# A change to a kernel

A Trainium2 kernel in raw Bass. Each change is traced through the code before it is run; then its result is given, and at the end why.

## The inputs

From the reference program:

~~~python
D_MODEL = 1024
BATCH = 1
SEQ = 256
DEPTH = 2
GRID_W = 64
CTX_LEN = 256
N_MIXERS = 2
N_POOL_LAYERS = (DEPTH + 1) // 2
N_DELTA_LAYERS = DEPTH // 2
NORM_EPS = 1e-6
POOL_WINDOWS = (2, 4, 8, 16)
N_POOL_GROUPS = 4
POOL_GROUP = D_MODEL // N_POOL_GROUPS
DN_HEADS = 8
DN_HEAD_DIM = D_MODEL // DN_HEADS
DN_CONV = 5
DN_CHUNK = 64
PEER_HEADS = 8
PEER_KEY_DIM = 256
PEER_N_KEYS = 128
PEER_N_EXPERTS = PEER_N_KEYS ** 2
PEER_TOPK = 16
PEER_BLOCK = 128
kernel_name = "hybrid_pool_deltanet_peer_dit"
_drawn_inputs = setup_inputs
def setup_inputs(seed: int = 0) -> dict:
    key = jax.random.key(seed)
    ks = jax.random.split(key, 24)
    D = D_MODEL
    f32 = jnp.float32
    nrm = lambda k, shape, s: jax.random.normal(k, shape, f32) * s
    dt = jnp.exp(jax.random.uniform(ks[13], (N_DELTA_LAYERS, 2, DN_HEADS), f32,
                                    minval=float(np.log(1e-3)), maxval=float(np.log(1e-1))))
    return {
        "x": nrm(ks[0], (BATCH, SEQ, D), 1.0),
        "c": nrm(ks[1], (BATCH, D), 1.0),
        "ctx": nrm(ks[2], (BATCH, CTX_LEN, D), 1.0),
        "c_ctx": nrm(ks[3], (D,), 1.0),
        "mod_w": nrm(ks[4], (DEPTH, D, 6 * D), 0.5 * D ** -0.5),
        "mod_b": nrm(ks[5], (DEPTH, 6 * D), 0.02),
        "norm1_g": 1.0 + nrm(ks[6], (DEPTH, D), 0.02),
        "norm2_g": 1.0 + nrm(ks[7], (DEPTH, D), 0.02),
        "pool_w": nrm(ks[8], (N_POOL_LAYERS, N_POOL_GROUPS, POOL_GROUP, POOL_GROUP), POOL_GROUP ** -0.5),
        "pool_scale": 1.0 + nrm(ks[9], (N_POOL_LAYERS, D), 0.1),
        "dn_w_in": nrm(ks[10], (N_DELTA_LAYERS, D, 4 * D + 4 * DN_HEADS), D ** -0.5),
        "dn_conv_w": nrm(ks[11], (N_DELTA_LAYERS, DN_CONV, 3 * D), DN_CONV ** -0.5),
        "dn_a_log": jnp.log(jax.random.uniform(ks[12], (N_DELTA_LAYERS, 2, DN_HEADS), f32, minval=1.0, maxval=16.0)),
        "dn_dt_bias": dt + jnp.log(-jnp.expm1(-dt)),
        "dn_norm_g": 1.0 + nrm(ks[14], (N_DELTA_LAYERS, DN_HEAD_DIM), 0.02),
        "dn_w_out": nrm(ks[15], (N_DELTA_LAYERS, D, D), D ** -0.5),
        "peer_wq": nrm(ks[16], (DEPTH, D, PEER_HEADS * PEER_KEY_DIM), D ** -0.5),
        "peer_keys": nrm(ks[17], (DEPTH, PEER_HEADS, 2, PEER_N_KEYS, PEER_KEY_DIM // 2), (PEER_KEY_DIM // 2) ** -0.5),
        "peer_u": nrm(ks[18], (DEPTH, PEER_N_EXPERTS, D), D ** -0.5),
        "peer_v": nrm(ks[19], (DEPTH, PEER_N_EXPERTS, D), 0.5),
        "final_g": 1.0 + nrm(ks[20], (D,), 0.02),
    }
def setup_inputs(seed=0):
    import zlib
    import numpy as np
    out = dict(_drawn_inputs(seed))
    spreads = {}
    factors = {'ctx': 3.055,
     'c_ctx': 4.378,
     'norm1_g': 4.146,
     'norm2_g': 3.287,
     'dn_norm_g': 8.0,
     'final_g': 2.952}
    for name, (base, spread) in spreads.items():
        noise = np.random.default_rng([zlib.crc32(name.encode()), seed]).standard_normal(out[name].shape)
        drawn = base * np.exp(spread * noise) if base else spread * noise
        out[name] = __import__('jax').numpy.asarray(drawn.astype(out[name].dtype))
    for name, factor in factors.items():
        out[name] = (out[name] * factor).astype(out[name].dtype)
    return out
~~~

## The kernel

This version passes the check below. Parts that the changes do not touch are left out, as marked.

~~~python
from contextlib import ExitStack
import numpy as np
import concourse.bass as bass
import concourse.mybir as mybir
F32 = mybir.dt.float32
F32R = mybir.dt.float32r
BF16 = mybir.dt.bfloat16
U32 = mybir.dt.uint32
I32 = mybir.dt.int32
ACT = mybir.ActivationFunctionType
ALU = mybir.AluOpType
AX = mybir.AxisListType
P = 128
D = 1024
NC = D // P
T = 256
DEPTH = 2
# ... lines 18 to 21 left out
HEADS = 8
TOPK = 16
NKEYS = 128
NT = T // P
NQ = 2 * HEADS
NE = NKEYS
NMOD = 6 * NC
MOD_RING = 8
GRP = 512
# ... lines 31 to 37 stand in the diff
AHEAD = 2
# ... lines 39 to 56 left out
NORM_PICK = (96, 22)
# ... lines 58 to 67 stand in the diff
    return 38 + KV_STEP * j
def build(nc, a, out):
    ctx = ExitStack()
    with ctx:
        def sb(name, shape, dt=F32):
            return ctx.enter_context(nc.sbuf_tensor(name, shape, dt))
        def sem(name):
            return ctx.enter_context(nc.semaphore(name))
# ... lines 76 to 80 left out
        h_hi = sb("h_hi", [P, NC, T], F32R)
        h_lo = sb("h_lo", [P, NC, T], F32R)
        hi_all, lo_all = (sb(x, [P, RING, NC, P], F32R) for x in ("hi", "lo"))
        hi, lo = ([x[:, i] for i in range(RING)] for x in (hi_all, lo_all))
        mods = sb("mods", [P, DEPTH, NMOD, 2])
        ident = sb("ident", [P, P])
        iota = sb("iota", [P, NCAND])
        cols = sb("cols", [P, 5])
        eps, one, eps_q, inv_d, w_q = (cols[:, i:i + 1] for i in range(5))
# ... lines 90 to 93 left out
        mark = sb("mark", [P, 16])
# ... lines 95 to 98 left out
        flat = buf[:, :, :].rearrange("p b t -> p (b t)")
        def region(block, shape, dt=F32):
            n = int(np.prod(shape))
            if dt == BF16:
                n //= 2
            v = flat[:, block * T:block * T + n]
            if dt != F32:
                v = v.bitcast(dt)
            names = "abc"[:len(shape)]
            if len(shape) > 1:
                v = v.rearrange(f"p ({' '.join(names)}) -> p {' '.join(names)}",
                                **{c: s for c, s in zip(names[1:], shape[1:])})
            return v
# ... lines 112 to 118 left out
        res = [region(0, (NC, T)), region(116, (NC, T))]
        sq = region(84, (NC, T))
        hn = region(92, (NC, T))
        nrm = region(100, (NC, T))
# ... lines 123 to 134 left out
        norm_sq = [sq, sq, x_pool, region(16, (NC, T))]
# ... lines 136 to 138 left out
        norm_std = [std, std, region(31, (T,)), region(29, (T,))]
# ... lines 140 to 146 stand in the diff
                names = "abcd"[:len(shape)]
# ... lines 148 to 150 left out
        cw = in_g4(40, 5, 3 * HEADS)
        w_ab = in_g4(160, NC, 4 * HEADS)
        ab_c = in_g4(416, 3, 4 * HEADS)
        glog = in_g4(512, 4, 4 * HEADS)
# ... lines 155 to 158 left out
        CH = P // 2
        NV = 2 * HEADS
        state = [at(29696 + 1024 * d, HEADS, P) for d in range(2)]
# ... lines 162 to 196 left out
        c_WT = lo_f[:, 1024:3072].rearrange("p (c d h i) -> p c d h i", c=2, d=2, h=HEADS)
        c_UM = at(2048, 2, HEADS, P)
        c_KG = at(20480, 2, HEADS, P)
# ... lines 200 to 224 left out
        ytok = region(16, (NT, D))
        sq_c = hn_c = region(16, (NC, T))
# ... lines 227 to 232 left out
        late_tiles = [region(b, (D,)) for b in (64, 68, 72, 76, 88, 124)]
        late_sums = region(110, (MOD_TILES[1],))
        c_late = region(112, (D,))
# ... lines 236 to 238 left out
        pY = ctx.enter_context(nc.psum_tensor("pY", [P, 4, 512], F32))
        pS_pair = ctx.enter_context(nc.psum_tensor("pS", [P, 2, 512], F32))
        pG_pair = ctx.enter_context(nc.psum_tensor("pG", [P, 2, 512], F32))
        pS = [pS_pair[:, i] for i in range(2)]
        pG = [pG_pair[:, i] for i in range(2)]
# ... lines 244 to 258 stand in the diff
        q_weight = w_q[:, :].to_broadcast([P, P])
# ... lines 260 to 263 left out
        evacuated = sem("evacuated")
# ... lines 265 to 281 left out
        mod_in = [sem(f"mod_in{i}") for i in range(MOD_RING)]
# ... lines 283 to 290 left out
        mod_tile_used = sem("mod_tile_used")
        dve = sem("dve")
        squares = sem("squares")
        squares_folded = sem("squares_folded")
        squares_summed = sem("squares_summed")
        mean_sq = sem("mean_sq")
        std_ready = sem("std_ready")
        normed = sem("normed")
        pool_mm = sem("pool_mm")
        res_ready = sem("res_ready")
        h_split = sem("h_split")
        h_hi_ready = sem("h_hi_ready")
# ... lines 303 to 308 left out
        fin_ready = sem("fin_ready")
        y_tok = sem("y_tok")
        y_chan = sem("y_chan")
# ... lines 312 to 325 left out
        c_up = pS_pair[:, :, :].rearrange("p a b -> p (a b)")
# ... lines 327 to 334 left out
        c_late_up = sem("c_late_up")
        ab_mm = sem("ab_mm")
        tap_first = sem("tap_first")
# ... lines 338 to 368 left out
        kg = sem("kg")
# ... lines 370 to 372 left out
        e_sb = sem("e_sb")
# ... lines 374 to 376 left out
        u_mm = sem("u_mm")
        u_sb = sem("u_sb")
        ws_mm = sem("ws_mm")
        vn = sem("vn")
        ds_mm = sem("ds_mm")
        s_upd = sem("s_upd")
# ... lines 383 to 389 left out
        o_scaled = sem("o_scaled")
# ... lines 391 to 396 stand in the diff
        K2 = KD + NKV + NIN + NC
        E2 = 2 * NQ
# ... lines 399 to 403 left out
            def loop(self, i, per):
                self.base, self.i, self.per, self.start = self.n, i, per, self.n
            def end(self, trips):
                assert self.n - self.base == self.per, (self.n - self.base, self.per)
                self.n, self.base = self.base + self.per * trips, None
            def link(self, ins):
                self.mark(ins)
                self.wait()
            def mark(self, ins):
                self.n += 1
                ins.then_inc(self.s, 1)
            def wait_but_one(self):
                self.eng.wait_ge(self.s, (self.n if self.base is None else self.i * self.per + self.n) - 1)
            def wait(self):
                self.eng.wait_ge(self.s, self.n if self.base is None else self.i * self.per + self.n)
        @block.sync
        def _(sp):
# ... lines 421 to 441 left out
            def stream(k0, d0, n_blocks):
                with sp.Fori(0, n_blocks // RING) as n:
                    for j in range(RING):
# ... lines 445 to 456 stand in the diff
            def stream_conv():
# ... lines 458 to 470 stand in the diff
                loads += [(q_pick(j - RING - AHEAD) + 2, 1, j) for j in range(RING + AHEAD, NQ + RING)]
                loads += [(X_ADDS[3] + 1, 1, j) for j in range(AHEAD, RING + AHEAD)]
# ... lines 473 to 479 left out
                        sp.dma_start(mod_tile, a["mod_tiles"][k]).then_inc(mod_tile_in, 16)
# ... lines 481 to 495 left out
        def _(act):
            s = nc.scalar
            tables = [0]
            def preload(func):
                s.activation(table[:, tables[0] % 10:tables[0] % 10 + 1], eps[:, :], func)
                tables[0] += 1
            act.wait_ge(ready, 3)
            act.wait_ge(cvec_in, 16)
# ... lines 504 to 511 stand in the diff
                if k == 1 or k > 3:
                    act.wait_ge(normed, (1, None, None, k, k, k, 8)[k - 1])
                s.activation(norm_std[k] if k < 4 else std_c if k == 4 else std, norm_bank(k), ACT.Sqrt,
                             bias=eps[:, :]).then_inc(std_ready, 1)
            def split_hi(n, k0, j):
                k = RING * n + (k0 + j) if n is not None else k0 + j
                slot = (k0 + j) % RING
                rounds = (k0 + j) // RING + 1
                act.wait_ge(raw_in[slot], (n + rounds) * 16 if n is not None else 16 * rounds)
                act.wait_ge(block_done, k + 1)
                s.copy(hi[slot][:, :, :], raw[slot][:, :, :]).then_inc(hi_ready, 1)
            def h_high(src, q):
                s.copy(h_hi[:, 4 * q:4 * q + 4, :], src[:, 4 * q:4 * q + 4, :]).then_inc(h_hi_ready, 1)
            def context_step(i):
# ... lines 526 to 572 left out
                for b in range(2):
# ... lines 574 to 579 left out
                    for q in range(2):
# ... lines 581 to 585 left out
                        if i == UW[b] + q + 6:
                            act.wait_ge(u_mm, 2 * b + q + 1)
# ... lines 588 to 593 stand in the diff
                        for d in range(2):
                            ins = s.copy(state[d][:, 4 * q:4 * q + 4, :], scan_bank(q, d).rearrange("p (h i) -> p h i", h=4))
# ... lines 596 to 772 left out
            def early_z(j):
                act.wait_ge(block_done, KZ + j + 1 + RING)
                s.copy(zs[:, j:j + 1, :], pS[j % 2][:, 0:T].unsqueeze(1)).then_inc(evacuated, 1)
            def cond_row():
# ... lines 777 to 791 stand in the diff
                act.wait_ge(gl_e, 4)
                s.activation(gtmp[:, 2:4], gtmp[:, 2:4], ACT.Ln, bias=one[:, :]).then_inc(gl_e, 1)
# ... lines 794 to 807 stand in the diff
                if b % 2 == 0:
# ... lines 809 to 899 left out
        def _(ve):
# ... lines 901 to 956 left out
            def norm(k, x, layer, sub, which):
                ve.wait_ge(std_ready, k + 1)
                link(v.reciprocal(inv_std, std))
                link(v.tensor_tensor(hn, x, inv_std.unsqueeze(1).to_broadcast([P, NC, T]), ALU.mult))
                for c in range(NC):
                    ins = v.tensor_scalar(nrm[:, c, :], hn[:, c, :], mods[:, layer, (3 * sub + 1) * NC + c, which:which + 1],
                                          mods[:, layer, 3 * sub * NC + c, which:which + 1], ALU.mult, ALU.add)
                ins.then_inc(normed, 1)
            def add_branch(x, ps_of, layer, sec, which, signal, c0=0, c1=NC):
                for c in range(c0, c1):
# ... lines 967 to 974 stand in the diff
                return pY[:, c // 2, (c % 2) * T:(c % 2) * T + T]
# ... lines 976 to 1059 left out
            def decay(f, part):
                t = slice(2 * f, 2 * f + 2)
# ... lines 1062 to 1070 stand in the diff
                    link(v.tensor_scalar(gl, gl, 0.0, None, ALU.max))
                    v.memset(mark[:, 8:9], 0.0).then_inc(gl_x, 1)
                else:
                    ve.wait_ge(gl_e, 3 + 2 * f)
                    link(v.tensor_tensor(gl, gl, gx, ALU.add))
                    link(v.tensor_tensor(gl, gl, rows(2), ALU.mult))
                    link(v.tensor_scalar(gl, gl, -1.0, None, ALU.mult))
                    log_beta = gl.rearrange("p t (d k h) -> p t d k h", d=2, k=2)[:, :, :, 1]
                    v.tensor_copy(lb_b[:, t, 0], log_beta[:, :, 0])
                    for k in range(2):
                        ins = v.tensor_copy(lb_b[:, 2 * f + k, 1], log_beta[:, 1 - k, 1])
                    link(ins)
                    v.memset(mark[:, 5:6], 0.0).then_inc(gl_done, 1)
# ... lines 1084 to 1094 left out
            def context_step(i):
# ... lines 1096 to 1153 left out
                for b in range(2):
# ... lines 1155 to 1175 left out
                    if i == UW[b] - 1:
                        ve.wait_ge(ex_ready, b + 1)
                        ve.wait_ge(beta_in, 1)
                        for gi, (d, q) in enumerate(GROUPS):
                            g = HEADS * d + 4 * q
                            ve.wait_ge(e_mm, 20 * b + 16 + gi + 1)
# ... lines 1182 to 1187 stand in the diff
                    context_update(0, 1, 0)
# ... lines 1189 to 1194 left out
            def context_vn(b, st):
# ... lines 1196 to 1202 stand in the diff
                    cc, _ = half(st, d)
# ... lines 1204 to 1210 stand in the diff
                u0, n0 = NT * HEADS * g, NPICK * g
# ... lines 1212 to 1214 left out
                def pick_step(u, i, u0=u0):
# ... lines 1216 to 1220 left out
                    elif i == 1:
                        for lo_, hi_, nb in RECTS:
                            o = cand[:, OFF[lo_]:OFF[lo_] + (hi_ - lo_) * nb].rearrange("p (a b) -> p a b", b=nb)
                            ins = v.scalar_tensor_tensor(o, top[2][:, u, lo_:hi_].unsqueeze(2).to_broadcast([P, hi_ - lo_, nb]), float(NKEYS),
# ... lines 1225 to 1324 left out
            def h_low(k, src):
                for q in range(2):
                    c = slice(4 * q, 4 * q + 4)
                    ve.wait_ge(h_hi_ready, 2 * k + q + 1)
                    v.tensor_tensor(h_lo[:, c, :], src[:, c, :], h_hi[:, c, :].bitcast(F32), ALU.subtract).then_inc(h_split, 4)
# ... lines 1330 to 1336 left out
            def late_mod(k, row):
                buf = k % len(late_tiles)
# ... lines 1339 to 1387 stand in the diff
            ve.wait_ge(mod_ready, 6)
            scale = mods[:, 1, 4 * NC:5 * NC, 0]
# ... lines 1390 to 1595 left out
            for f in range(2):
                ve.wait_ge(h_hi_ready, 2 * 5 + f + 1)
                for c in range(4 * f, 4 * f + 4):
                    v.scalar_tensor_tensor(h_lo[:, c, :], nrm[:, c, :], mods[:, 1, 3 * NC + c, 0:1], h_hi[:, c, :].bitcast(F32),
# ... lines 1600 to 1606 stand in the diff
            ve.wait_ge(fin_ready, 7)
# ... lines 1608 to 1614 left out
        def _(pool):
# ... lines 1616 to 1628 left out
            def context_step(i):
# ... lines 1630 to 1638 left out
                for b in range(2):
# ... lines 1640 to 1646 left out
                    for d in range(2):
                        if i == (PREP + 37, SCAN[0] + 16)[b] + 3 * d:
# ... lines 1649 to 1652 left out
                            ins = g_.tensor_tensor(c_KG[:, d], c_KT[:, BODIES[b][1][d]], ex[:, b, d, 1].unsqueeze(2).to_broadcast([P, HEADS, P]), ALU.mult)
                            if d:
                                ins.then_inc(kg, 1)
            def gather_rows(g, table):
                for i in range(NPICK):
# ... lines 1658 to 1664 left out
                    g_.indirect_dma_start(rows_uv[n % ROW_RING].rearrange("p a d -> p (a d)"), None, table,
                                          bass.IndirectOffsetOnAxis(expert[:, i:i + 1].bitcast(U32), 0)).then_inc(row_in[n % ROW_RING], 16)
            keys_of(0, 1)
# ... lines 1668 to 1676 stand in the diff
                    for j in range(RING):
# ... lines 1678 to 1708 left out
        def _(pe):
# ... lines 1710 to 1727 left out
            def to_channels(*groups):
                for m in groups:
# ... lines 1730 to 1732 left out
                    for q in range(GRP // P):
                        t_.matmul(pG[0][:, 8 * m + 2 * q:8 * m + 2 * q + 2], row[m % 2][:, q * P:(q + 1) * P], both_parts,
                                  start=True, stop=True, skip_group_check=True).then_inc(mods_T, 1)
            def norm(k):
# ... lines 1737 to 1743 stand in the diff
                for r in range(NT):
# ... lines 1745 to 1796 left out
            def s_block(n, k0, e0, j, out, banks, split=None):
                slot = (k0 + j) % RING
                pe.wait_ge(lo_ready, RING * n + (k0 + j + 1 + RING) if n is not None else k0 + j + 1 + RING)
                pe.wait_ge(evacuated, RING * n + (e0 + j + 3 - banks) if n is not None else e0 + j + 3 - banks)
                for c in range(NC):
                    if split is not None:
                        pe.wait_ge(h_split, NC * split + c + 1)
                    t_.matmul(out, hi[slot][:, c, :], h_hi[:, c, :], start=(c == 0), stop=False)
                    t_.matmul(out, hi[slot][:, c, :], h_lo[:, c, :], start=False, stop=False)
                    mm = t_.matmul(out, lo[slot][:, c, :], h_hi[:, c, :], start=False, stop=(c == NC - 1))
                mm.then_inc(block_done, 1)
                return mm
            def conv_blocks(k, e, nb):
                with pe.Fori(0, nb // RING) as n:
                    for j in range(RING):
                        s_block(n, k, e, j, pY[:, j, 0:T], RING)
            def s_blocks(k, e, nb):
# ... lines 1814 to 1836 stand in the diff
                for r in range(NT):
# ... lines 1838 to 1876 left out
                for b in range(2):
# ... lines 1878 to 1899 left out
                    for lv in range(5):
                        if i == LEVELS[b] + LEVEL_STEP * lv:
                            if lv == 0:
# ... lines 1903 to 1912 stand in the diff
                                mm.then_inc(rp, 1)
                        if i == LEVELS[b] + LEVEL_STEP * lv + 2:
                            for gi, (d, q) in enumerate(GROUPS):
                                g = HEADS * d + 4 * q
                                pe.wait_ge(x_ready, 20 * b + 4 * lv + gi + 1)
                                for hh in range(4):
                                    for r in HALVES:
                                        e, x = c_EE[r, g + hh, 0, :], c_X[r, g + hh, :]
                                        mm = mm1(c_banks[gi][r, T + CH * hh:T + CH * hh + CH], *((e, x) if lv < 4 else (x, e)))
                                mm.then_inc(e_mm, 1)
                    for q in range(2):
# ... lines 1924 to 1931 left out
                        if i == UW[b] + q + 4:
                            pe.wait_ge(wt_sb, 2 * b + q + 1)
                            for d in range(2):
                                for hh in range(4):
                                    for st in range(2):
# ... lines 1937 to 1942 stand in the diff
                if i == SCAN[0] + 3:
# ... lines 1944 to 1950 left out
            def context_ws(b, st):
                pe.wait_ge(u_sb, 2 * b + 2)
                pe.wait_ge(wt_sb, 2 * b + 2)
                pe.wait_ge(s_upd, 4 * b + 2 * st + 1)
                for q in range(2):
# ... lines 1956 to 1973 stand in the diff
                if q:
                    pe.wait_ge(fin_ready, 1)
# ... lines 1976 to 1979 left out
            def sparse_peer(g, k0, e0, split):
# ... lines 1981 to 2017 left out
                for i in range(NPICK):
# ... lines 2019 to 2060 left out
                    if g < 2 and i == NORM_PICK[g]:
                        pe.wait_ge(scores_read, HEADS * (g + 1))
                        pe.wait_ge(res_ready, 6)
                        norm(3 + g)
# ... lines 2065 to 2079 stand in the diff
                for i in range(2, 4):
                    for h in range(HEADS):
                        mm = t_.matmul(pG[1][:, P + HEADS * i + h:P + HEADS * i + h + 1], k_sq[1][:, h, (i % 2) * P:(i % 2 + 1) * P], inv_d[:, :],
# ... lines 2083 to 2091 stand in the diff
            for j in range(AHEAD):
# ... lines 2093 to 2294 left out
            pe.wait_ge(squares_summed, 1)
# ... lines 2296 to 2302 stand in the diff
def blocks_of(m):
# ... lines 2304 to 2318 left out
    for lv in range(1, 6):
# ... lines 2320 to 2337 left out
    bias = np.stack([x["dn_dt_bias"][0], np.zeros((2, HEADS), np.float32)], 1).reshape(-1)
# ... lines 2339 to 2350 left out
        "mod_tiles": f(np.concatenate([x["mod_w"][0][:, MOD_TILE0 * P:], x["mod_w"][1]], 1).T.reshape(-1, P, NC, P).transpose(0, 1, 3, 2).reshape(-1, P, D)),
# ... lines 2352 to 2370 left out
~~~

## The check

Each version is built for the chip and then run in the instruction-level simulator with its race detector on. The run must end, and the outputs must be finite and agree with the reference within bounds. A version can fail by a data race, a semaphore race, a deadlock, NaN or inf, wrong values, a read of memory that it has not written, or a refusal by the build. The simulator fills memory that was never written with NaN and refuses most reads of bytes that still belong to an earlier tile. The race detector takes semaphore waits and drains, with what follows from them, as order. Queue order serves between TensorE's matmuls and transposes, except in the row-tile case below; on another engine it does not order a compute instruction's write after an earlier compute instruction's read, whatever the distance. It also counts as data races, when nothing orders them, two engines on one PSUM bank and 32-partition quadrant, reads included; two matmuls from different row tiles of one tiling mode into one bank and quadrant; and two Pool instructions in which different Q7 cores both read or both write the same 16 partitions, the cores being counted from each operand's start partition. A wait on an engine's compute instruction covers its earlier compute instructions. Most reads of SBUF or PSUM bytes last written under another tensor's name are refused, padding included.

## Change 1, to the kernel above

~~~diff
--- before.py
+++ after.py
@@ -31,7 +31,6 @@
 N_GRP = 6 * D // GRP
 FRONT_GRP = 10
 MOD_TILES = (26, 30)
-MOD_TRIP = 3
 MOD_TILE0 = 5 * NC
 NIN = 4 * NC
 RING = 4
@@ -58,10 +57,12 @@
 KV_STEP = 5
 PREP = 133
 LEVEL_STEP = 6
-LEVELS = (157, 210)
-UW = (187, 240)
-SCAN = (196, 249)
-GAP_TILES = 12
+LEVELS = (157, 212)
+UW = (187, 241)
+SCAN = (196, 250)
+GAP_TILES = 4
+PAIR_TILES = (0, 3) + (2,) * 9 + (5,)
+X_HALF = {"turn": 207, "add": (210, 211), "square": 213, "mean": 216, "root": 217, "inverse": 221, "scale": 222, "shift": (233, 234), "high": 249, "low": 253}
 def q_pick(j):
     return TOPK * (HEADS - 1 + j // 2) + 22 + 4 * (j % 2)
 def kv_pick(j):
@@ -140,7 +141,11 @@
         conv_x = region(8, (3 * HEADS, T))
         zs = region(32, (HEADS, T))
         conv_k, conv_v = region(96, (HEADS, T)), region(116, (HEADS, T))
-        sq_x = region(32, (NC, T))
+        HALF = [slice(0, P), slice(P, T)]
+        xh_sq = [region(96, (NC, P)), region(32, (NC, P))]
+        xh_hat = [region(100, (NC, P)), region(36, (NC, P))]
+        xh_norm = [region(96, (NC, P)), region(40, (NC, P))]
+        xh_std = [flat[:, 29536:29536 + P], region(44, (P,))]
         def in_g4(off, *shape):
             v = g4_all[:, off:off + int(np.prod(shape))]
             if len(shape) > 1:
@@ -244,15 +249,21 @@
         banks = [pS[0], pS[1], pG[0], pG[1]]
         c_banks = [pY[:, 0], pY[:, 1], pG[0], pG[1]]
         def norm_bank(k):
-            return (pG[1] if k < 2 else pY[:, 3] if k < 5 else pS[1] if k == 5 else pG[0])[:, 0:T]
+            return (pG[1] if k < 2 else pY[:, 3] if k < 5 else pG[0])[:, 0:T]
+        def x_turned(r, c):
+            return (pS[c // 4] if r else pY[:, c // 4])[:, P * (c % 4):P * (c % 4) + P]
+        x_mean_bank = [pG[1][:, T:T + P], pY[:, 3, 0:P]]
+        ab_bank = [pY[:, 2, 0:4 * HEADS], pG[1][:, 96:96 + 4 * HEADS]]
         def by_head(bank):
             return bank.rearrange("p (h i) -> p h i", h=HEADS)
         def four(bank):
             return bank[:, 0:T].rearrange("p (h i) -> p h i", h=4)
         def level_out(gi):
             return c_banks[gi][:, T:2 * T].rearrange("p (h i) -> p h i", h=4)
-        def scan_bank(q, d):
-            return c_banks[2 * (1 - q) + d]
+        def scan_bank(q, d, last=False):
+            return pG[d] if last else c_banks[2 * (1 - q) + d]
+        def ws_bank(q, last=False):
+            return pG[q] if last else c_banks[q]
         def context_conv(j):
             return (conv_k if j < HEADS else conv_v)[:, j % HEADS]
         ones_mean = inv_d[:, :].to_broadcast([P, P])
@@ -391,6 +402,13 @@
         o_T = sem("o_T")
         o_norm = sem("o_norm")
         y_res = sem("y_res")
+        x_chan = sem("x_chan")
+        x_res = sem("x_res")
+        x_sq = sem("x_sq")
+        x_mean = sem("x_mean")
+        x_std = sem("x_std")
+        x_normed = sem("x_normed")
+        x_hi = sem("x_hi")
         block = ctx.enter_context(nc.Block())
         KD = 2 * L0
         NKV = 2 * HEADS
@@ -445,12 +463,10 @@
                         sp.wait_ge(lo_ready, RING * n + (k0 + j + 1))
                         sp.dma_start(raw[j][:, :, :], a["blocks"][bass.ds(RING * n + (d0 + j), 1)]
                                      .rearrange("o p c e -> p (o c) e")).then_inc(raw_in[j], 16)
-            def late_mods(trip):
-                for j in range(MOD_TRIP):
-                    k = MOD_TRIP * trip + j
-                    if k >= len(late_tiles):
-                        sp.wait_ge(mod_tile_used, MOD_TILES[0] + k - len(late_tiles) + 1)
-                    sp.dma_start(late_tiles[k % len(late_tiles)], a["mod_tiles"][MOD_TILES[0] + k]).then_inc(mod_in[k % len(late_tiles)], 16)
+            def late_tile(k):
+                if k >= len(late_tiles):
+                    sp.wait_ge(mod_tile_used, MOD_TILES[0] + k - len(late_tiles) + 1)
+                sp.dma_start(late_tiles[k % len(late_tiles)], a["mod_tiles"][MOD_TILES[0] + k]).then_inc(mod_in[k % len(late_tiles)], 16)
             def conv_block(b):
                 sp.wait_ge(lo_ready, KD + b + 1)
                 sp.dma_start(raw[b % RING][:, :, :], a["blocks"][W_IN + HEADS + b if b < NKV else W_IN + b - NKV]).then_inc(raw_in[b % RING], 16)
@@ -458,13 +474,15 @@
                 for b in range(RING, NKV + RING):
                     conv_block(b)
                 sp.wait_ge(row_used, 2 * NPICK)
-                for trip in range(GAP_TILES // MOD_TRIP):
-                    late_mods(trip)
-                for trip in range(3 * HEADS // RING):
-                    if trip:
-                        for j in range(RING):
-                            conv_block(NKV + RING * trip + j)
-                    late_mods(GAP_TILES // MOD_TRIP + trip)
+                used_at = [0, 0, 1, 2] + [2 * p + 3 for p, n in enumerate(PAIR_TILES) for _ in range(n)]
+                ring = len(late_tiles)
+                loads = [(used_at[k - ring] if k >= ring else -RING, 0, k) for k in range(MOD_TILES[1])]
+                loads += [(b - RING - 1, 1, b) for b in range(RING, 3 * HEADS)]
+                for _, kind, k in sorted(loads):
+                    if kind:
+                        conv_block(NKV + k)
+                    else:
+                        late_tile(k)
             def peer_stream():
                 sp.wait_ge(scores_done, HEADS)
                 loads = [(3 * TOPK + TOPK * (n // 2) + 6 + 5 * (n % 2), 0, n) for n in range(MOD_TILES[0])]
@@ -504,8 +522,8 @@
             s.activation(small[:, 128:128 + 2 * NC], c_vec, ACT.Silu).then_inc(silu_done, 1)
             def norm(k, x, wait):
                 wait()
-                s.activation(norm_sq[k] if k < 4 else sq_c if k == 4 else sq_x if k == 5 else sq, x, ACT.Square).then_inc(squares, 1)
-                if k not in (2, 3, 4, 5):
+                s.activation(norm_sq[k] if k < 4 else sq_c if k == 4 else sq, x, ACT.Square).then_inc(squares, 1)
+                if k not in (2, 3, 4):
                     norm_root(k)
             def norm_root(k):
                 act.wait_ge(mean_sq, k + 1)
@@ -588,6 +606,22 @@
                             for st in range(2):
                                 ins = s.copy(c_UM[:, st, 4 * q:4 * q + 4, :], c_banks[2 * q + st].rearrange("p (h t) -> p h t", h=4))
                             ins.then_inc(u_sb, 1)
+                if i == X_HALF["square"]:
+                    act.wait_ge(x_res, 1)
+                    s.activation(xh_sq[0], res[0][:, :, HALF[0]], ACT.Square).then_inc(x_sq, 1)
+                if i == X_HALF["root"]:
+                    act.wait_ge(x_mean, 1)
+                    s.activation(xh_std[0], x_mean_bank[0], ACT.Sqrt, bias=eps[:, :]).then_inc(x_std, 1)
+                    preload(ACT.Gelu)
+                if i == X_HALF["high"]:
+                    act.wait_ge(u_mm, 4)
+                    act.wait_ge(kg, 2)
+                    act.wait_ge(x_normed, 1)
+                    s.copy(h_hi[:, :, HALF[0]], xh_norm[0]).then_inc(x_hi, 1)
+                for j in range(AHEAD):
+                    if i == X_HALF["high"] + 2 + j:
+                        act.wait_ge(u_mm, 4)
+                        split_hi(None, KD + NKV, j)
                 if i == SCAN[0] + 2:
                     for q in range(2):
                         act.wait_ge(ds_mm, q + 1)
@@ -777,15 +811,24 @@
                 act.wait_ge(c_late_in, 16)
                 act.wait_ge(std_ready, 6)
                 s.copy(c_up, c_late).then_inc(c_late_up, 1)
-            for j in range(AHEAD):
-                split_hi(None, KD + NKV, j)
-            norm(5, res[0], lambda: act.wait_ge(fin_ready, 3))
-            norm_root(5)
+            def x_square(f):
+                c = slice(4 * f, 4 * f + 4)
+                return s.activation(xh_sq[1][:, c], res[0][:, c, HALF[1]], ACT.Square)
+            def x_high(f):
+                c = slice(4 * f, 4 * f + 4)
+                s.copy(h_hi[:, c, HALF[1]], xh_norm[1][:, c]).then_inc(h_hi_ready, 1)
+            preload(ACT.Sqrt)
+            act.wait_ge(x_res, 2)
+            x_square(0).then_inc(x_sq, 1)
+            act.wait_ge(fin_ready, 3)
+            x_square(1).then_inc(squares, 1)
+            act.wait_ge(mean_sq, 6)
+            s.activation(xh_std[1], x_mean_bank[1], ACT.Sqrt, bias=eps[:, :]).then_inc(std_ready, 1)
+            act.wait_ge(x_normed, 2)
+            x_high(0)
+            act.wait_ge(normed, 6)
+            x_high(1)
             cond_row()
-            act.wait_ge(kg, 2)
-            act.wait_ge(normed, 6)
-            for q in range(2):
-                h_high(nrm, q)
             def decay_logs():
                 act.wait_ge(gl_x, 2)
                 s.activation(gtmp[:, 2:4], gtmp[:, 2:4], ACT.Exp).then_inc(gl_e, 1)
@@ -794,14 +837,15 @@
             def key_squares():
                 act.wait_ge(silu_c, NKV // RING + 2 * HEADS // RING)
                 s.activation(k_sq[1], conv_x[:, HEADS:2 * HEADS], ACT.Square).then_inc(l2_sq, 1)
-            conv_blocks(KD + NKV, E2 + NKV, 0, conv_x, 3 * HEADS, (decay_logs, lambda: None), key_squares)
+            conv_blocks(KD + NKV, E2 + NKV, 0, conv_x, 3 * HEADS, (lambda: act.wait_ge(ds_mm, 8), decay_logs), key_squares)
             for j in range(AHEAD):
                 split_hi(None, KZ, j + AHEAD)
-                early_z(j)
             act.wait_ge(l2_mm, 2)
             act.wait_ge(gl_done, 2)
             s.activation(logs[:, 2:4], pG[1][:, P + 16:P + 32].rearrange("p (a h) -> p a h", a=2), ACT.Ln, bias=eps[:, :], scale=float(D)).then_inc(logs_in, 1)
             preload(ACT.Exp)
+            for j in range(AHEAD):
+                early_z(j)
             act.wait_ge(tabs_built, 2)
             s.activation(beta[:, 2:4], lb_b[:, 2:4], ACT.Exp).then_inc(beta_in, 1)
             def prepare(b, ph):
@@ -967,8 +1011,24 @@
                     i = v.scalar_tensor_tensor(x[:, c, :], ps_of(c), mods[:, layer, sec * NC + c, which:which + 1],
                                                x[:, c, :], ALU.mult, ALU.add)
                 i.then_inc(signal, 1)
-            def y_moved(c):
-                return (pS[0], pS[1], pY[:, 2], pY[:, 3])[c // 2][:, (c % 2) * T:(c % 2) * T + T]
+            def x_residual(r, f):
+                for c in range(4 * f, 4 * f + 4):
+                    x = res[0][:, c, HALF[r]]
+                    ins = v.scalar_tensor_tensor(x, x_turned(r, c), mods[:, 0, 5 * NC + c, 0:1], x, ALU.mult, ALU.add)
+                return ins
+            def x_inverse(r):
+                link(v.reciprocal(xh_std[r], xh_std[r]))
+            def x_scale(r):
+                link(v.tensor_tensor(xh_hat[r], res[0][:, :, HALF[r]], xh_std[r].unsqueeze(1).to_broadcast([P, NC, P]), ALU.mult))
+            def x_shift(r, f):
+                for c in range(4 * f, 4 * f + 4):
+                    ins = v.tensor_scalar(xh_norm[r][:, c], xh_hat[r][:, c], mods[:, 1, NC + c, 0:1], mods[:, 1, c, 0:1], ALU.mult, ALU.add)
+                return ins
+            def x_low(r, c, signal, n):
+                v.tensor_tensor(h_lo[:, c, HALF[r]], xh_norm[r][:, c], h_hi[:, c, HALF[r]].bitcast(F32), ALU.subtract).then_inc(signal, n)
+            def x_logs(r):
+                ve.wait_ge(ab_mm, 2 + r)
+                link(v.tensor_tensor(glog[:, 2 + r], ab_bank[r], ab_c[:, 0], ALU.mult))
             def y_half(c):
                 return pS[c // 2 % 2][:, (c % 2) * T:(c % 2) * T + T]
             def y_chunk(c):
@@ -1062,9 +1122,12 @@
                 gl, gx = glog[:, t], gtmp[:, t]
                 rows = lambda i: ab_c[:, i:i + 1, :].to_broadcast([P, 2, 4 * HEADS])
                 if part == 0:
-                    ve.wait_ge(ab_mm, f + 1)
-                    ab = (pG[1][:, 64:128] if f else pY[:, 3, 0:64]).rearrange("p (a b) -> p a b", a=2)
-                    link(v.tensor_tensor(gl, ab, rows(0), ALU.mult))
+                    if f == 0:
+                        ve.wait_ge(ab_mm, 1)
+                        ab = pY[:, 3, 0:64].rearrange("p (a b) -> p a b", a=2)
+                        link(v.tensor_tensor(gl, ab, rows(0), ALU.mult))
+                    else:
+                        x_logs(1)
                     link(v.tensor_tensor(gl, gl, rows(1), ALU.add))
                     ch.mark(v.scalar_tensor_tensor(gx, gl, -1.0, gl, ALU.mult, ALU.min))
                     ch.wait()
@@ -1182,6 +1245,24 @@
                             per_row = lambda x: x[:, 4 * q:4 * q + 4].unsqueeze(2).to_broadcast([P, 4, CH])
                             v.tensor_tensor(c_X[:, g:g + 4, :], level_out(gi), per_row(ex[:, b, d, 0]), ALU.mult)
                             v.tensor_tensor(c_BE[b][:, g:g + 4, :], level_out(gi), per_row(beta[:, b, d]), ALU.mult).then_inc(ew, 1)
+                for f in range(2):
+                    if i == X_HALF["add"][f]:
+                        ve.wait_ge(x_chan, 1)
+                        ins = x_residual(0, f)
+                        if f:
+                            ins.then_inc(x_res, 1)
+                    if i == X_HALF["shift"][f]:
+                        ins = x_shift(0, f)
+                        if f:
+                            ins.then_inc(x_normed, 1)
+                if i == X_HALF["inverse"]:
+                    ve.wait_ge(x_std, 1)
+                    x_inverse(0)
+                if i == X_HALF["scale"]:
+                    x_scale(0)
+                if i == X_HALF["low"]:
+                    ve.wait_ge(x_hi, 1)
+                    x_low(0, slice(0, NC), x_hi, 1)
                 if i == SCAN[0] + 5:
                     context_vn(0, 1)
                 if i == SCAN[0] + 8:
@@ -1196,7 +1277,7 @@
                 for q in range(2):
                     ve.wait_ge(ws_mm, 4 * b + 2 * st + q + 1)
                     x = c_UM[:, st, 4 * q:4 * q + 4, :]
-                    v.tensor_tensor(x, x, c_banks[q].rearrange("p (h t) -> p h t", h=4), ALU.subtract).then_inc(vn, 3 if b + q == 0 else 1)
+                    v.tensor_tensor(x, x, ws_bank(q, b + st == 2).rearrange("p (h t) -> p h t", h=4), ALU.subtract).then_inc(vn, 3 if b + q == 0 else 1)
             def context_update(b, st, q):
                 ve.wait_ge(ds_mm, 4 * b + 2 * st + q + 1)
                 for d in range(2):
@@ -1204,7 +1285,7 @@
                     for hh in range(4):
                         h = 4 * q + hh
                         ins = v.scalar_tensor_tensor(state[d][:, h, :], state[d][:, h, :], ex[:, b, d, 2 + cc, h:h + 1],
-                                                     scan_bank(q, d)[:, P * hh:P * hh + P], ALU.mult, ALU.add)
+                                                     scan_bank(q, d, b + st == 2)[:, P * hh:P * hh + P], ALU.mult, ALU.add)
                 ins.then_inc(s_upd, 1)
             def sparse_peer(g, k0, after=None):
                 val, pos = top[0], top[1]
@@ -1339,49 +1420,54 @@
                 ve.wait_ge(mod_in[buf], 16 * (front_rounds + k // len(late_tiles) + 1))
                 v.scalar_tensor_tensor(late_tiles[buf], row, 1.0, late_tiles[buf], ALU.mult, ALU.mult,
                                        accum_out=late_sums[:, k:k + 1]).then_inc(mod_tile_used, 1)
+            for f in range(2):
+                ve.wait_ge(x_chan, 2 + f)
+                x_residual(1, f).then_inc(fin_ready if f else x_res, 1)
             context_update(1, 0, 1)
+            x_logs(0)
+            ve.wait_ge(std_ready, 6)
+            x_inverse(1)
+            x_scale(1)
+            for f in range(2):
+                x_shift(1, f).then_inc(normed if f else x_normed, 1)
+            for f in range(2):
+                ve.wait_ge(h_hi_ready, 2 * 3 + f + 1)
+                x_low(1, slice(4 * f, 4 * f + 4), h_split, 4)
             context_vn(1, 1)
-            ve.wait_ge(y_chan, 3)
-            add_branch(res[0], y_moved, 0, 5, 0, fin_ready)
-            for q in range(2):
-                context_update(1, 1, q)
             ve.wait_ge(c_late_in, 16)
-            late_mod(0, c_late)
-            norm(5, res[0], 1, 0, 0)
-            for k in range(1, 5):
+            for k in range(GAP_TILES - 1):
                 late_mod(k, c_late)
-            h_low(3, nrm)
-            decay(1, 0)
-            for k in range(5, GAP_TILES):
-                late_mod(k, c_late)
-            def conv_section(c0, w0, dst, nb):
-                with ve.Fori(0, nb // (2 * RING)) as n:
-                    ch.loop(n, 2 * RING * 3)
-                    for p in range(RING):
-                        for i in (0, 1, 3, 4):
-                            for j in (2 * p, 2 * p + 1):
-                                if i == 0:
-                                    ve.wait_ge(tap_first, 2 * RING * n + (c0 + j + 1))
-                                elif i == 4 and j % 2:
-                                    ch.wait()
-                                else:
-                                    ch.wait_but_one()
-                                t0, t1 = max(0, 2 - i), min(T, T + 2 - i)
-                                o = dst[:, bass.ds(2 * RING * n + j, 1), t0:t1].rearrange("p o t -> p (o t)")
-                                ins = v.scalar_tensor_tensor(o, pY[:, j % RING, t0 + i - 2:t1 + i - 2], cw[:, i, bass.ds(2 * RING * n + (w0 + j), 1)],
-                                                             o, ALU.mult, ALU.add)
-                                if i < 4:
-                                    ch.mark(ins)
-                                else:
-                                    ins.then_inc(evacuated, 1)
-                        for k in ((0, 1), (2,), (3, 4), (5,))[p]:
-                            ve.wait_ge(c_late_up, 1)
-                            ve.wait_ge(mod_in[k], 16 * n + 16 * (front_rounds + GAP_TILES // (2 * MOD_TRIP) + 1))
-                            v.scalar_tensor_tensor(late_tiles[k], c_up, 1.0, late_tiles[k], ALU.mult, ALU.mult,
-                                                   accum_out=late_sums[:, bass.ds(2 * MOD_TRIP * n + (GAP_TILES + k), 1)]).then_inc(mod_tile_used, 1)
-                    ch.end(nb // (2 * RING))
-            conv_section(NKV, 0, conv_x, 3 * HEADS)
-            decay(1, 1)
+            context_update(1, 1, 0)
+            late_mod(GAP_TILES - 1, c_late)
+            def taps(p):
+                for i in (0, 1, 3, 4):
+                    for j in (2 * p, 2 * p + 1):
+                        if i == 0:
+                            ve.wait_ge(tap_first, NKV + j + 1)
+                        elif i == 4 and j % 2:
+                            ch.wait()
+                        else:
+                            ch.wait_but_one()
+                        t0, t1 = max(0, 2 - i), min(T, T + 2 - i)
+                        o = conv_x[:, j, t0:t1]
+                        ins = v.scalar_tensor_tensor(o, pY[:, j % RING, t0 + i - 2:t1 + i - 2], cw[:, i, j:j + 1], o, ALU.mult, ALU.add)
+                        if i < 4:
+                            ch.mark(ins)
+                        else:
+                            ins.then_inc(evacuated, 1)
+            k = GAP_TILES
+            for p in range(3 * HEADS // 2):
+                taps(p)
+                if p == 0:
+                    context_update(1, 1, 1)
+                if p == 1:
+                    decay(1, 0)
+                    ve.wait_ge(c_late_up, 1)
+                if p == 3 * HEADS // 2 - 1:
+                    decay(1, 1)
+                for _ in range(PAIR_TILES[p]):
+                    late_mod(k, c_up)
+                    k += 1
             ve.wait_ge(mod_tile_used, sum(MOD_TILES))
             m0 = NMOD - MOD_TILES[1]
             v.tensor_tensor(mods[:, 1, m0:NMOD, 0], late_sums, small[:, NMOD + m0:2 * NMOD], ALU.add).then_inc(mod_ready, 1)
@@ -1600,7 +1686,7 @@
                                            ALU.add, ALU.subtract).then_inc(h_split, 1)
             sparse_peer(2, K2)
             for q in range(4):
-                ve.wait_ge(y_chan, 4 + q)
+                ve.wait_ge(y_chan, 3 + q)
                 for c in (2 * q, 2 * q + 1):
                     i = v.scalar_tensor_tensor(res[0][:, c, :], y_chunk(c), mods[:, 1, 5 * NC + c, 0:1], res[0][:, c, :], ALU.mult, ALU.add)
                 i.then_inc(fin_ready, 1)
@@ -1668,9 +1754,10 @@
             gather_rows(0, a["experts0"])
             gather_rows(1, a["experts0"])
             pool.dma_start(c_late, a["c_row"][0:1, :].to_broadcast([P, D])).then_inc(c_late_in, 16)
-            pool.wait_ge(ws_mm, 8)
             for j in range(AHEAD):
                 pool.wait_ge(hi_ready, KD + NKV + j + 1)
+                if j:
+                    pool.wait_ge(ws_mm, 8)
                 g_.tensor_tensor(lo[j][:, :, :], raw[j][:, :, :], hi[j][:, :, :].bitcast(F32), ALU.subtract).then_inc(lo_ready, 1)
             def lo_blocks(k, nb):
                 with pool.Fori(0, nb // RING) as n:
@@ -1737,7 +1824,7 @@
                 pe.wait_ge(squares, k + 1)
                 pe.wait_ge(std_ready, k)
                 for c in range(NC):
-                    mm = t_.matmul(norm_bank(k), ones_mean, (norm_sq[k] if k < 4 else sq_c if k == 4 else sq_x if k == 5 else sq)[:, c, :],
+                    mm = t_.matmul(norm_bank(k), ones_mean, (norm_sq[k] if k < 4 else sq_c if k == 4 else sq)[:, c, :],
                                    start=(c == 0), stop=(c == NC - 1))
                 mm.then_inc(mean_sq, 1)
             def pool_project(w):
@@ -1814,23 +1901,29 @@
                 with pe.Fori(0, nb // RING) as n:
                     for j in range(RING):
                         s_block(n, k, e, j, pS[j % 2][:, 0:T], 2)
-            def y_transposed(g):
-                pe.wait_ge(y_tok, 3 * (g + 1))
+            def y_transposed():
+                pe.wait_ge(y_tok, 9)
                 for c in range(NC):
                     for r in range(NT):
-                        bank = (pS[0], pS[1], pY[:, 2], pY[:, 3])[c // 2] if g == 1 else pY[:, c // 2]
-                        mm = t_.transpose(bank[:, (c % 2) * T + r * P:(c % 2) * T + (r + 1) * P],
+                        mm = t_.transpose(pY[:, c // 2, (c % 2) * T + r * P:(c % 2) * T + (r + 1) * P],
                                           ytok[:, r, c * P:(c + 1) * P], ident[:, :])
-                    if g == 2 and c % 2:
+                    if c % 2:
                         mm.then_inc(y_chan, 1)
-                if g < 2:
-                    mm.then_inc(y_chan, 1)
+            def x_transposed(r):
+                for c in range(NC):
+                    mm = t_.transpose(x_turned(r, c), ytok[:, r, c * P:(c + 1) * P], ident[:, :])
+                    if c == NC - 1 or r and c == NC // 2 - 1:
+                        mm.then_inc(x_chan, 1)
+            def x_mean_part(r, f):
+                for c in range(4 * f, 4 * f + 4):
+                    mm = t_.matmul(x_mean_bank[r], ones_mean, xh_sq[r][:, c], start=(c == 0), stop=(c == NC - 1), skip_group_check=True)
+                return mm
             def mm1(o, l, x, start=True, stop=True):
                 return t_.matmul(o, l, x, start=start, stop=stop, skip_group_check=True)
             HALVES = [slice(0, CH), slice(CH, P)]
             def ab_tile(k, r, out):
                 for c in range(NC):
-                    mm = t_.matmul(out, (nrm if k else h_ctx)[:, c, r * P:(r + 1) * P], w_ab[:, c, :],
+                    mm = t_.matmul(out, xh_norm[r][:, c] if k else h_ctx[:, c, r * P:(r + 1) * P], w_ab[:, c, :],
                                    start=(c == 0), stop=(c == NC - 1), skip_group_check=True)
                 return mm
             def context_step(i):
@@ -1903,10 +1996,13 @@
                                 pe.wait_ge(et_sb, 2 * b + 2)
                                 if b:
                                     pe.wait_ge(s_upd, 5)
+                                    pe.wait_ge(x_res, 1)
                             for gi, (d, q) in enumerate(GROUPS):
                                 g = HEADS * d + 4 * q
                                 if lv:
                                     pe.wait_ge(e_sb, 16 * b + 4 * (lv - 1) + gi + 1)
+                                if b and lv == 1 and gi == 3:
+                                    pe.wait_ge(x_std, 1)
                                 for hh in range(4):
                                     for r in HALVES:
                                         mm = mm1(c_banks[gi][r, CH * hh:CH * hh + CH], c_BE[b][r, g + hh, :], c_EE[r, g + hh, 1, :])
@@ -1937,6 +2033,15 @@
                                         _, r = half(st, d)
                                         mm = mm1(c_banks[2 * q + st][r, P * hh:P * hh + P], c_BE[b][r, HEADS * d + 4 * q + hh, :], c_VT[r, tiles[d], 4 * q + hh, :])
                             mm.then_inc(u_mm, 1)
+                if i == X_HALF["turn"]:
+                    pe.wait_ge(s_upd, 5)
+                    pe.wait_ge(y_tok, 4)
+                    x_transposed(0)
+                if i == X_HALF["mean"]:
+                    pe.wait_ge(x_sq, 1)
+                    pe.wait_ge(e_sb, 20)
+                    x_mean_part(0, 0)
+                    x_mean_part(0, 1).then_inc(x_mean, 1)
                 if i == SCAN[0]:
                     pe.wait_ge(u_sb, 2)
                     context_ds(0, 0)
@@ -1956,18 +2061,20 @@
                     for hh in range(4):
                         for d in range(2):
                             cc, r = half(st, d)
-                            mm = mm1(c_banks[q][r, P * hh:P * hh + P], c_WT[:, cc, d, 4 * q + hh, :], state[d][:, 4 * q + hh, :])
+                            mm = mm1(ws_bank(q, b + st == 2)[r, P * hh:P * hh + P], c_WT[:, cc, d, 4 * q + hh, :], state[d][:, 4 * q + hh, :])
                     mm.then_inc(ws_mm, 3 if b + q == 0 else 1)
-            def context_ds(b, st):
+            def context_ds(b, st, qs=(0, 1)):
                 pe.wait_ge(kg, b + 1)
                 if b or st:
                     pe.wait_ge(vn, 4 * b + 2 * st + 2)
-                for q in range(2):
+                for q in qs:
+                    if b + st == 2 and q:
+                        pe.wait_ge(s_upd, 8)
                     for hh in range(4):
                         for d in range(2):
                             _, r = half(st, d)
                             h = 4 * q + hh
-                            mm = mm1(scan_bank(q, d)[:, P * hh:P * hh + P], c_KG[r, d, h, :], c_UM[r, st, h, :])
+                            mm = mm1(scan_bank(q, d, b + st == 2)[:, P * hh:P * hh + P], c_KG[r, d, h, :], c_UM[r, st, h, :])
                     mm.then_inc(ds_mm, 1)
             def ctx_transposed(q):
                 pe.wait_ge(y_tok, 3)
@@ -2065,15 +2172,14 @@
             sparse_peer(0, 0, 0, 0)
             sparse_peer(1, L0, NQ, 1)
             pe.wait_ge(y_tok, 6)
-            y_transposed(1)
+            x_transposed(1)
+            pe.wait_ge(x_normed, 1)
+            ab_tile(1, 0, ab_bank[0]).then_inc(ab_mm, 1)
+            pe.wait_ge(x_sq, 2)
+            x_mean_part(1, 0)
+            pe.wait_ge(squares, 6)
+            x_mean_part(1, 1).then_inc(mean_sq, 1)
             context_ws(1, 1)
-            context_ds(1, 1)
-            norm(5)
-            pe.wait_ge(normed, 6)
-            for r in range(NT):
-                mm = ab_tile(1, r, pG[1][:, 64 + 32 * r:96 + 32 * r])
-            mm.then_inc(ab_mm, 1)
-            pe.wait_ge(s_upd, 9)
             def key_sums():
                 pe.wait_ge(l2_sq, 2)
                 pe.wait_ge(gl_x, 2)
@@ -2083,9 +2189,15 @@
                                        start=True, stop=True, skip_group_check=True)
                 mm.then_inc(l2_mm, 1)
             pe.wait_ge(h_split, NC * 4)
-            conv_blocks(KD + NKV, E2 + NKV, 3 * HEADS - RING)
+            for j in range(RING):
+                s_block(None, KD + NKV, E2 + NKV, j, pY[:, j, 0:T], RING)
+                if j in (0, 2):
+                    context_ds(1, 1, (j // 2,))
+            pe.wait_ge(normed, 6)
+            pe.wait_ge(s_upd, 9)
+            ab_tile(1, 1, ab_bank[1]).then_inc(ab_mm, 1)
+            conv_blocks(KD + NKV + RING, E2 + NKV + RING, 3 * HEADS - RING)
             key_sums()
-            conv_blocks(KD + NKV + 3 * HEADS - RING, E2 + NKV + 3 * HEADS - RING, RING)
             def early_z(j):
                 s_block(None, KD + NKV + 3 * HEADS, E2 + NKV + 3 * HEADS, j, pS[j % 2][:, 0:T], 2)
             pe.wait_ge(mod_tile_used, sum(MOD_TILES))
@@ -2296,7 +2408,7 @@
             square_sum(6 + NC - 1, 0)
             square_sum(6 + NC, NC - 1).then_inc(mean_sq, 1)
             sparse_peer(2, K2, E3, 5)
-            y_transposed(2)
+            y_transposed()
             for c in range(NC):
                 mm = square_sum(6 + NC + c // 2 + 1, c)
             mm.then_inc(mean_sq, 1)
~~~

### Trace

1. The diff, hunk by hunk.
- Constants: LEVELS[1] 212, UW[1] 241, SCAN[1] 250, GAP_TILES 4, PAIR_TILES, X_HALF.
- Buffers: sq_x goes. xh_sq, xh_hat, xh_norm and xh_std arrive at blocks 96/32, 100/36, 96/40, and words 29536 / block 44.
- Banks: x_turned, x_mean_bank, ab_bank. The last ws/scan moves to pG.
- Seven semaphores, x_chan to x_hi.
- SP: late tiles and conv loads are merged by sorted key.
- ACT: half-0 square/root/high and two hi splits inside context_step, half-1 work after it, new conv hooks, early_z after the logs.
- DVE: half residual/inverse/scale/shift/low, x_logs, an unrolled taps loop, y_chan 3+q.
- Pool: lo[0] is written before ws_mm 8.
- PE: x_transposed, x_mean_part, split ab_tile, ds(1,1) split around blocks, key_sums later.

2. SP counts. PAIR_TILES sums to 0+3+18+5 = 26; with GAP_TILES that is 30 = MOD_TILES[1], over 12 pairs. `range(RING, 3 * HEADS)` gives b = 4..23, 20 loads, as in the old trips. Can the single queue lock? Tile 6 has key 0, after b=4 (key -1), and waits for tile 0, which DVE uses before the taps. Tile 10 has key 5, waits for tile 4 (pair 1), and stands behind b=9, whose load needs an earlier block split; DVE wants tile 10 only after pair 3. Tile 29 waits for tile 23, used at pair 10, key 23, behind all conv loads. A tile keyed 2p+3 has conv blocks up to 2p+7 ahead of it, and pair p needs only 2p and 2p+1. No cycle.

3. Half 0, transposes. PE at 207 waits s_upd 5 and y_tok 4, then writes pY banks 0 and 1; x_chan becomes 1 at c=7. DVE at 210 waits x_chan 1 and reads them; at 211 x_res becomes 1. PE at 212, lv 0, now has `pe.wait_ge(x_res, 1)` before writing c_banks[0] and [1]. The bank handover closes both ways.

4. Half 0, mean. Does the pG[1] 256..383 write at 216 meet a level read? It waits e_sb 20 = 16+4*0+3+1, the evacuation of gi 3 at lv 0. ACT reads the mean at 217. The next PE use of pG[1] is lv 1, gi 3 at 218, gated by x_std 1. The accumulation's start clears only bits, and the eight matmuls run together, so neighbouring single-shot groups lose nothing. The Trainium skill on PSUM says first_mm clears bits, not data.

5. Half 0, SBUF. xh_norm[0] overwrites xh_sq[0]: PE's read precedes x_mean, then x_std, then DVE 221. Inverse and scale are linked, and shift reads a linked result. xh_std[0] spans words 29536..29663, inside c_late (28672..29695). Does the c_late DMA land on it? The Pool queue issues it only after gather_rows(1), whose last gathers need rows near the end of group 1 to be used, while DVE's last read is at 222. The ring constant is left out, but a ring deep enough to undo a gap of some thirty picks would not fit the printed layout. DVE's late_mod reads c_late after c_late_in 16.

6. High and low. ACT 249 waits u_mm 4, kg 2, x_normed 1; DVE 253 waits x_hi 1. x_hi is raised by ACT, then by DVE after its own wait, so no ambiguity. The hi splits at 251 and 252 come after u_mm 4. Pool's lo[0] is words 0..1023 of lo; c_WT is words 1024..3071, slots 1 and 2. Slot 1 keeps ws_mm 8 through `if j`. What sits in slot 0 is left out, but hi_ready carries u_mm 4.

7. Half 1. x_transposed(1) raises x_chan to 2 and 3, bank by bank; DVE waits 2 + f. x_res becomes 2 and fin_ready 3. ACT squares c 0..3 after x_res 2, the rest after fin_ready 3; squares is 6. PE's mean goes to pY[3], mean_sq 6; ACT root, std_ready 6. DVE shift: x_normed 2, normed 6; h_hi_ready 7 and 8; h_split gains 4+4 to reach 32, which PE awaits. ab_bank[0] in pY[2] is read by x_logs(0) before DVE raises h_split, so block 2 cannot overwrite it early. The root's read of pY[3] is ahead of block 3 through std_ready.

8. Last scan in pG. context_ws(1,1) waits s_upd 7, update(1,0,1), so pG's update(1,0,0) read is done. vn 8 precedes ds q=0. ds q=1 reuses pG and waits s_upd 8, update(1,1,0), which DVE issues before taps(0). ab_tile(1,1) in pG[1] waits s_upd 9, after taps(0), which needs only blocks 0 and 1. PE has issued block 2 before ds q=1, so nothing circles.

9. conv_x against c_UM. c_UM st=1 is words 3072..4095, conv_x blocks 4..7. ds(1,1) reads it late, and ACT's first hook waits ds_mm 8. Would the hook block hi splits that block 2 needs? That would need it ahead of the first ring; its call position is left out. A hook after four blocks fits both needs. This stays unproved but not contradicted.

10. Taps. With i=0 on both blocks marked, i=1 even waits n-1, which covers its own block. i=4 even also uses n-1; i=4 odd waits n because i=4 even is unmarked. decay(1,0) waits ab_mm 3 after taps(1); PE raises it after blocks 0..3. decay_logs needs gl_x 2, raised there. key_sums after all blocks waits l2_sq 2 and gl_x 2, both raised without l2_mm. c_up is read only after c_late_up; the ACT copy into pS follows fin_ready 3, DVE's last x_turned(1) read.

11. Tail counts. y_chan: the context transposes leave 2, as the old wait for 3 shows. The x path no longer increments it, so group 2 gives 3..6 and DVE waits 3 + q. ACT's early_z moved behind l2_mm and gl_done; PE's early z needs mod_tile_used 56, DVE work placed after decay(1,1), which depends on ACT's decay_logs only. Split j=3 needs just blocks before KZ.

12. Block 40..44 and 96..103 occupancy in context time is set by omitted lines, and so are the last context step's index and the hook position; printed lines show no clash. The riskiest new access is the pG reuse by ds(1,1) q=1, closed by `pe.wait_ge(s_upd, 8)`. The forecast is a pass, with a data race as the main residual risk.

Verdict before the run: it passes the check (chance of passing: 72 in 100).

### Result

The version passed the check. It also gave the right result on a Trainium2 chip.

## Why change 1 passed

A near version failed with a data race:

~~~text
PsumBankConflict: PSUM bank conflict (core 0): PE WRITE(pG) and the earlier Activation READ(pG) both use PSUM bank 7, partitions 0-31, and nothing orders them: the earlier instruction is Activation instruction #1758 and engine PE is only synchronized with Activation instructions through #1754.
Prior Instruction I-4159 : ACT Activation wait:S[x_mean]>=1 out=[dt.float32@buf_set+29536:[[32768, 128], [1, 128]]] in=[dt.float32@pG_set+768:[[1024, 128], [1, 128]], dt.float32@cols_set:[[5, 128], [1, 1]], 1, 0] func=ActivationFunctionType.Sqrt  update:S[x_std]++1
[cut]
~~~

From that version to this one:

~~~diff
--- before.py
+++ after.py
@@ -63,5 +63,5 @@
 GAP_TILES = 4
 PAIR_TILES = (0, 3) + (2,) * 9 + (5,)
-X_HALF = {"turn": 207, "add": (210, 211), "square": 213, "mean": 217, "root": 219, "inverse": 221, "scale": 222, "shift": (233, 234), "high": 249, "low": 253}
+X_HALF = {"turn": 207, "add": (210, 211), "square": 213, "mean": 216, "root": 217, "inverse": 221, "scale": 222, "shift": (233, 234), "high": 249, "low": 253}
 def q_pick(j):
     return TOPK * (HEADS - 1 + j // 2) + 22 + 4 * (j % 2)
@@ -2002,4 +2002,6 @@
                                 if lv:
                                     pe.wait_ge(e_sb, 16 * b + 4 * (lv - 1) + gi + 1)
+                                if b and lv == 1 and gi == 3:
+                                    pe.wait_ge(x_std, 1)
                                 for hh in range(4):
                                     for r in HALVES:
@@ -2010,6 +2012,4 @@
                                 g = HEADS * d + 4 * q
                                 pe.wait_ge(x_ready, 20 * b + 4 * lv + gi + 1)
-                                if b and lv == 1 and gi == 3:
-                                    pe.wait_ge(x_std, 1)
                                 for hh in range(4):
                                     for r in HALVES:
~~~

The easiest place to break is PSUM bank 7, `pG[1]`, during the overlap of half 0 with context block 1. PE writes the mean into columns 256..383 at 216. ACT reads it for the `Sqrt` at 217. At 218 (`LEVELS[1]` 212 plus `LEVEL_STEP` 6), PE's level 1 `rp` matmuls for `gi` 3 write columns 0..255 of the same bank. The columns differ, but the bank and quadrants are the same. The Trainium skill on PSUM makes that a collision even against a read, and the check counts it as a race.

One line that orders the pair is `pe.wait_ge(x_std, 1)` under `if b and lv == 1 and gi == 3:`, placed ahead of those `rp` matmuls; with the root at 217, PE's `diag_ready` wait of pick 218 covers the `Sqrt` as well, since ACT issues the `Sqrt` before that pick's `diags` activation. `x_std` is incremented by the ACT instruction that reads the bank.

In the near version the same wait stood only ahead of the `e_mm` matmuls two steps later, at 220, so the `rp` writes at 218 came before it. The message names that pair's earlier half: the `Sqrt` reading `pG_set+768`, with `update:S[x_std]++1`. The PE instruction is not printed; it is likely the first `rp` matmul of `gi` 3.

Moving mean and root from 217 and 219 to 216 and 217 puts both before 218. The earlier wait with the old root at 219 is not run.

The trace in hindsight. The forecast was right. Step 4 decided it: it places the mean in `pG[1]` at 216, the ACT read at 217 and the next PE use at 218 behind `x_std` 1, which is the very pair of the near version. Step 12 names the `pG` reuse behind `s_upd` 8 as riskiest, a different access from the one that the near run broke.

Step 5 rested on a guess about the row ring's depth, step 9 on the unseen call position of the hook in `conv_blocks`, and step 12 on unseen occupancy of the reused blocks. The pass settles these three for the simulator's run: no race on `c_late`, no deadlock at the hook, no clash in the blocks.

To carry over. When a small result is placed in free columns of a PSUM bank that another engine's pipeline still uses, find the first later write to any column of that bank and check that the wait on the reader stands ahead of that write, not ahead of a later group in the same bank.
